# A change to a kernel

A Trainium2 kernel in raw Bass. Each change is traced through the code before it is run; then its result is given, and at the end why.

## The inputs

From the reference program:

~~~python
D_MODEL = 1024
BATCH = 1
SEQ = 256
DEPTH = 1
CONV_W = D_MODEL
CONV_K = 3
M_HEADS = 8
M_V = D_MODEL
M_DV = M_V // M_HEADS
M_DK = M_DV // 2
M_QK = M_HEADS * M_DK
QK_CONV_K = 4
CHUNK = 64
P_HEADS = 8
N_KEYS = 128
N_EXPERTS = N_KEYS * N_KEYS
P_TOPK = 16
P_DQ = 256
P_DKH = P_DQ // 2
P_BLOCK = 128
EPS = 1e-6
_IN_SIZES = (CONV_W, CONV_W, CONV_W, M_QK, M_QK, M_V, M_V, M_HEADS, M_HEADS, D_MODEL, D_MODEL)
IN_WIDTH = sum(_IN_SIZES)
SPLIT_IDX = tuple(int(s) for s in np.cumsum(_IN_SIZES)[:-1])
HEAD_DIM = 64
N_ATTN_HEADS = 8
ATTN_WIDTH = N_ATTN_HEADS * HEAD_DIM
LRU_WIDTH = D_MODEL - ATTN_WIDTH
N_LRU_BLOCKS = 8
LRU_BLOCK = LRU_WIDTH // N_LRU_BLOCKS
MIX_WIDTH = ATTN_WIDTH + LRU_WIDTH
IN_WIDTH_2 = 3 * ATTN_WIDTH + 2 * LRU_WIDTH
CONV_WIDTH = 4
LRU_C = 8.0
D_FF = 4 * D_MODEL
BLOCK_Q = 128
_drawn_inputs = setup_inputs
def setup_inputs(seed=0):
    out = dict(first_inputs(seed))
    for name, value in second_inputs(seed + 1).items():
        if name != "x":
            out[name + "_2"] = value
    return out
def setup_inputs(seed=0):
    import zlib
    import numpy as np
    out = dict(_drawn_inputs(seed))
    spreads = {}
    factors = {'norm1_pre': 2.814,
     'norm1_post': 3.609,
     'b_igate': 64.0,
     'mh_norm_w': 6.229,
     'norm2_post': 8.0,
     'norm1_g_2': 4.39,
     'conv_b_2': 6.39,
     'b_rg_2': 37.788,
     'b_ig_2': 31.492,
     'q_norm_g_2': 8.0,
     'k_norm_g_2': 8.0,
     'norm2_g_2': 9.342}
    for name, (base, spread) in spreads.items():
        noise = np.random.default_rng([zlib.crc32(name.encode()), seed]).standard_normal(out[name].shape)
        drawn = base * np.exp(spread * noise) if base else spread * noise
        out[name] = __import__('jax').numpy.asarray(drawn.astype(out[name].dtype))
    for name, factor in factors.items():
        out[name] = (out[name] * factor).astype(out[name].dtype)
    return out
~~~

## The kernel

This version passes the check below. Parts that the changes do not touch are left out, as marked.

~~~python
import numpy as np
import concourse.bass as bass
from concourse import mybir
from contextlib import ExitStack
f32 = mybir.dt.float32
bf16 = mybir.dt.bfloat16
f32r = mybir.dt.float32r
u32 = mybir.dt.uint32
ALU = mybir.AluOpType
AF = mybir.ActivationFunctionType
AX = mybir.AxisListType
EPS = 1e-6
NEG = -1.0e30
LOWEST = -3.4e38
T, D = 256, 1024
NS = 5
NB = 3
NG = 11
NGB = 8
H2 = [slice(0, 512), slice(512, 1024)]
# ... lines 21 to 24 left out
        self.now = None
    def inc(self, s=None, value=None):
        s = self.order if s is None else s
        self.counts[s.name] = self.counts.get(s.name, 0) + 1
        assert value is None or value == self.counts[s.name], (s.name, value, self.counts[s.name])
        self.now = (s, self.counts[s.name])
        return s, 1
# ... lines 32 to 79 left out
    at = {(name[0], 2 * name[1] + c): n for n, (name, i, c, kind) in enumerate(chunks)}
# ... lines 81 to 92 left out
    for i, (_, key, r0, c0, blocks, cols) in enumerate(LOADS):
# ... lines 94 to 99 left out
def build_program(nc, A, out):
    ctx = ExitStack()
    def sem(name):
        return ctx.enter_context(nc.semaphore(name))
    def sb(name, shape, dt=f32):
        return ctx.enter_context(nc.sbuf_tensor(name, shape, dt))
    loads, chunks = LOADS, CHUNKS
    load_at = {o[0]: i for i, o in enumerate(loads)}
    chunk_at = {}
    for n, (name, i, c, kind) in enumerate(chunks):
        chunk_at[(name[0], 2 * name[1] + c)] = n
    WQ0 = chunk_at["wq", 0]
# ... lines 112 to 115 left out
    s_x, s_p0, s_p1, s_gbias, s_if, s_bd, s_nb, s_n2, s_out = [sem("s_" + n) for n in (
        "x", "params0", "params1", "gate_bias", "w_if", "block_diag", "norm_bcast", "norms2", "out")]
    s_chunk, s_tr, s_ada0, s_adaR, s_gate, s_mlb, s_mlqk, s_mlo, s_score, s_comb, s_lgt, s_cum, s_val, s_lrug, s_first = [
        sem("s_" + n) for n in ("chunk", "transposed", "ada0_mm", "ada_mm", "gates_mm", "ml_bcast", "ml_qk", "ml_out",
                                "score_mm", "combine", "logits", "cums", "values", "lru_gates", "first_half")]
    (s_act, s_hi, s_fhi, s_nsq, s_nsd, s_cs, s_h, s_pad, s_silu, s_gx, s_v, s_mlw, s_hm, s_c, s_sig, s_sgm, s_sk, s_q,
     s_sct, s_ex, s_gelu, s_dg, s_lamx, s_v2, s_xl, s_rgt, s_w1, s_a2s, s_glg, s_relu) = [sem("s_" + n) for n in (
        "act", "hi", "feat_hi", "norm_sq", "norm_sd", "cs", "h_act", "pad", "silu", "gate_x", "v", "ml_w", "hm", "c",
        "sig", "sig_gm", "skeys", "q", "sct", "ex", "gelu", "dg", "lam_x", "v2", "xl", "lru_act", "w1", "a2_sqrt",
# ... lines 125 to 135 stand in the diff
        at = {}
        for name, n in steps:
            for i in range(n):
                at[name, i] = len(at) + 1
        return at
    TR = counted(("p0", 1), ("x", 4), ("gates", 1), ("p1", 1), ("hm", 8), ("sk", 4), ("h2", 4), ("h3", 4), ("qk2", 4),
                 ("h4", 4))
    FHI = counted(("h", 4), ("wif", 1), ("ya", 8), ("ym", 8), ("mix", 8), ("h2", 4), ("h3", 4), ("val_a", 4),
# ... lines 144 to 154 stand in the diff
    ROUTE_AT = [2 if 4 <= i < 16 else int(i >= 16 and i % 16 < 12 and i // 16 + 2 < 16) for i in range(256)]
    EXP_AFTER = {1: 1, 3: 2} | {4 * n + 1: n + 2 for n in range(1, 14)}
# ... lines 157 to 163 stand in the diff
    SLOT = [i % NS if i < I_WQ else (A0, A1)[(i - I_WQ) % 2] if i < I_Q2 else (I_WQ + i - I_Q2) % NS
# ... lines 165 to 171 left out
    xs = sb("xs", [128, 2, D])
    bc0 = sb("bc0", [128, D])
    bcs = sb("bcs", [128, 3, D])
    ident = sb("ident", [128, 128])
    masks = sb("masks", [128, 384])
# ... lines 177 to 182 left out
    sm = sb("sm", [128, 160])
    gb = sb("gb", [8, 2])
    tri = sb("tri", [128, 2, 128])
    warm = sb("warm", [128, 2])
# ... lines 187 to 189 left out
    banks = [ctx.enter_context(nc.psum_tensor(f"bank{i}", [128, 512], f32)) for i in range(8)]
    stage = ExitStack()
    def st(name, shape, dt=f32):
        return stage.enter_context(nc.sbuf_tensor(name, shape, dt))
    hh = st("hh", [128, 8, T], f32r)
    hl = st("hl", [128, 8, T], f32r)
# ... lines 196 to 214 left out
    hfh = feats.enter_context(nc.sbuf_tensor("hfh", [128, 8, T], f32r))
    hfl = feats.enter_context(nc.sbuf_tensor("hfl", [128, 8, T], f32r))
    h2t = st("h2t", [128, 2, D])
    qT = st("qT", [128, 2, T])
    skT = st("skT", [128, 16, 128])
    sct = st("sct", [128, 2, 4, 128])
    pk = st("pk", [128, 1088])
    rx = st("rx", [128, 3, 40])
    pku = st("pku", [128, 64], u32)
    ei = st("ei", [128, 2, 128], u32)
    za = st("za", [128, 2, 32])
# ... lines 226 to 228 left out
    xn3 = feats.enter_context(nc.sbuf_tensor("xn3", [128, 2, D], f32))
    mxh = st("mxh", [128, 8, T], f32r)
    mxl = st("mxl", [128, 8, T], f32r)
# ... lines 232 to 236 left out
    gl = st("gl", [128, 4, T])
# ... lines 238 to 252 left out
    bc = [bc0[:, :], bcs[:, 1, :], bcs[:, 0, :], bcs[:, 2, :]]
    aT, emT, dn, ssm, rsm = sm[:, 16:32], sm[:, 32:48], sm[:, 48:64], sm[:, 64:80], sm[:, 80:96]
    S1 = sm[:, 8:16]
    hm = xn[:, :, :].rearrange("p a (h c) -> p (a h) c", h=8)
    wbuf = [scr[:, 0:384], scr[:, 384:768]]
# ... lines 258 to 263 stand in the diff
    lam_s = [sm[:, 4 * i:4 * i + 4] for i in range(2, 7)]
    l3 = lam_s[3]
    s8 = sm[:, 128:160]
    sqb = mixT[:, 0:4, :].rearrange("p a b -> p (a b)")
    a2 = xlp[:, :, 0:256]
# ... lines 269 to 291 left out
        hi = whi[n % NB][:, :].rearrange("p (a b) -> p a b", a=v.shape[1])
        lo = wlo[n % NB][:, :].rearrange("p (a b) -> p a b", a=v.shape[1])
# ... lines 294 to 299 left out
    def tensor_program(e):
        o = Own(s_chunk)
        frees = [()] * 8
        def bank(b):
            for s, v in frees[b]:
                e.wait_ge(s, v)
            return banks[b]
# ... lines 307 to 310 left out
        def split_done(n):
            e.wait_ge(s_hi, n + 1)
            e.wait_ge(s_lov, n + 1)
            return chunk_of(n)[2:]
        def product(name, f, b, xh, xl_, by_k=None):
# ... lines 316 to 326 left out
        def part(name, j, c, two, xh, xl_, start, stop, by_k=None, first=None):
            n = chunk_at[name, 2 * j + c]
            hi, lo = split_done(n)
            for a in range(2):
                s_ = slice(128 * a, 128 * a + 128)
                for kk in range(2):
                    k = 4 * j + 2 * c + kk
                    if by_k:
                        by_k(k)
                    e.matmul(two[a][:, :], xh[:, k, s_], hi[:, kk, :], start=start and kk == 0, stop=False)
                    e.matmul(two[a][:, :], xh[:, k, s_], lo[:, kk, :], start=False, stop=False)
                    r = e.matmul(two[a][:, :], xl_[:, k, s_], hi[:, kk, :], start=False, stop=stop and kk == 1)
                if a == 0 and first:
                    r.then_inc(*o.inc(s_first, first))
            r.then_inc(*o.inc(s_chunk, n + 1))
        def token_product(name, b0, b1, xh, xl_, by_k=None, first=None):
# ... lines 343 to 348 stand in the diff
        e.wait_ge(s_p0, 16 * len(P0))
        transposes(banks[7], [rows0[0:120, :]], 120, "p0", 0)
        frees[7] = ((s_pc, 1),)
        pb = banks[6]
# ... lines 353 to 374 left out
        frees[6] = ((s_S1, 1),)
# ... lines 376 to 392 left out
        frees[6] = ((s_gpre, 1),)
        token_product("v0", 4, 5, hh, hl)
        frees[4], frees[5] = ((s_v, 1),), ((s_v, 2),)
        token_product("v1", 0, 1, hh, hl)
        frees[0], frees[1] = ((s_v, 3),), ((s_v, 4),)
        pb = bank(7)
# ... lines 399 to 405 left out
        frees[7] = ((s_cols, 1),)
        e.wait_ge(s_p1, 16 * (len(P1) + 4))
        transposes(bank(6), [rows1[0:82, :]], 82, "p1", 0)
        frees[6] = ((s_pc, 2),)
# ... lines 410 to 490 left out
        def mix_ready(k):
# ... lines 492 to 500 stand in the diff
            pb = bank((2, 3, 6, 7)[g])
            transposes(pb, [slot(n)[:, 4 * g + f, :] for f in range(4)], 128, "sk", g)
            frees[(2, 3, 6, 7)[g]] = ((s_sk, g + 1),)
        def half_scores(h, a, pb, at):
            for c in range(2):
                r = e.matmul(pb[:, at + 128 * c:at + 128 * c + 128], qT[:, c, 128 * a:128 * a + 128],
                             skT[:, 2 * h + c, :], start=True, stop=True)
            return r
        def scores(h):
# ... lines 510 to 513 left out
            frees[3] = ((s_sct, SC_DONE[h, 1]),)
        def twice(v):
            return v.unsqueeze(1).to_broadcast([128, 2, 128])
# ... lines 517 to 534 stand in the diff
            q = bank(c)[:, 0:256].rearrange("p (r t) -> p r t", r=2)
            for k in range(8):
                e.wait_ge(s_fhi, FHI["h2", k // 4])
# ... lines 538 to 558 stand in the diff
                e.wait_ge(s_dg, i + 1)
# ... lines 560 to 597 stand in the diff
        token_product("v2", 6, 7, hfh, hfl)
        frees[6], frees[7] = ((s_v2, 1),), ((s_v2, 2),)
# ... lines 600 to 658 left out
        logits(1)
# ... lines 660 to 666 stand in the diff
                e.wait_ge(s_flp, FLP["lru", (k - 4) // 2])
            else:
                e.wait_ge(s_fhi, FHI["val_a", 2 * k + 1] if k < 2 else FHI["val_b", 2 * k - 3])
                e.wait_ge(s_flv, FLV["val", 2 * k + 1])
        wp = [[bank(0), bank(1)], [bank(2), bank(3)]]
# ... lines 672 to 674 left out
        wp_parts(0, False, True)
# ... lines 676 to 686 stand in the diff
            for a in range(2):
                e.wait_ge(s_fhi, FHI["h4", 2 * a + g])
                e.wait_ge(s_flv, FLV["h4", 2 * a + g])
# ... lines 690 to 693 left out
        for g in range(32):
            hi, lo = split_done(chunk_at["dn", g])
# ... lines 696 to 709 left out
    def scalar_program(e):
        o = Own(s_act)
        def hi(n):
            i, v, h, _ = chunk_of(n)
            e.wait_ge(*arrived(i))
            if n >= NB:
                e.wait_ge(s_chunk, n - NB + 1)
            e.activation(h, v, AF.Copy).then_inc(*o.inc(s_hi, n + 1))
# ... lines 718 to 722 left out
        def load_sqrt():
            e.wait_ge(s_id, 1)
            e.wait_ge(*o.now)
            e.activation(warm[:, 1:2], warm[:, 0:1], AF.Sqrt).then_inc(*o.inc())
# ... lines 727 to 732 stand in the diff
                         AF.Copy).then_inc(*o.inc(s_fhi, FHI[mark, 2 * a + g]))
# ... lines 734 to 826 left out
        for f in range(8):
# ... lines 828 to 830 left out
            e.activation(hh[:, f, :], mix[:, f, :], AF.Copy).then_inc(*o.inc(s_fhi, FHI["mix", f]))
        for i in range(4):
            taken("wo0", i)
# ... lines 834 to 870 stand in the diff
                         AF.Copy).then_inc(*o.inc(s_sk, g + 1))
        tokens_square(0)
# ... lines 873 to 883 stand in the diff
        e.activation(lam_s[0], lam, AF.Abs).then_inc(*o.inc(s_lamx, 1))
        e.wait_ge(s_lamx, 1)
        e.activation(lam_s[1], lam_s[0], AF.Exp, scale=-1.0).then_inc(*o.inc(s_lamx, 2))
        e.wait_ge(s_lamx, 2)
        e.activation(lam_s[3], lam_s[1], AF.Ln, bias=1.0).then_inc(*o.inc(s_lamx, 3))
        route_exp(0)
# ... lines 890 to 896 stand in the diff
            e.wait_ge(s_score, SC_DONE[h, 1])
            e.activation(sct[:, h % 2, :, :], banks[3][:, :].rearrange("p (a b) -> p a b", a=4), AF.Copy).then_inc(
                *o.inc(s_sct, SC_DONE[h, 1]))
# ... lines 900 to 903 left out
        def gelu(g):
            n, c = g // 4, 4 * (g % 4)
            e.wait_ge(s_dot, 4 * g + 4)
            if n >= 2 and c == 0:
                e.wait_ge(s_dg, 16 * n - 16)
# ... lines 909 to 939 stand in the diff
                if g in EXP_AFTER:
                    route_exp(EXP_AFTER[g])
                if q == 1 and n < 12:
# ... lines 943 to 956 stand in the diff
            hi(WQ0 + 19 + m)
        for wi, nm in enumerate(("q2", "k2")):
# ... lines 959 to 1006 left out
        e.activation(a2, a2, AF.Sqrt, scale=-1.0).then_inc(*o.inc(s_a2s, 1))
# ... lines 1008 to 1023 left out
        load_sqrt()
# ... lines 1025 to 1037 stand in the diff
            if g >= 3:
# ... lines 1039 to 1045 left out
    def vector_program(e):
        o = Own(s_vec)
        def lo(n):
            _, v, h, l = chunk_of(n)
            e.wait_ge(s_hi, n + 1)
            e.tensor_tensor(l, v, h.bitcast(f32), ALU.subtract).then_inc(*o.inc(s_lov, n + 1))
# ... lines 1052 to 1056 left out
        def var(r, ssq, count, *mark):
            e.tensor_scalar(r, ssq, 1.0 / count, EPS, ALU.mult, ALU.add).then_inc(*o.inc(s_var, NORM[mark]))
# ... lines 1059 to 1064 stand in the diff
            e.tensor_tensor(hfl[s_], pb[:, :].rearrange("p (k t) -> p k t", k=4), hfh[s_].bitcast(f32),
                            ALU.subtract).then_inc(*o.inc(s_flv, FLV[mark, 2 * a + g]))
        def conv(dst, src, w, c, taps, s, bias=None):
# ... lines 1068 to 1297 left out
        for i in range(4):
            for m in ahead(chunk_at["wo0", i]):
                lo(m)
# ... lines 1301 to 1329 stand in the diff
            features_lo(0, g, banks[(6, 7)[g]], "h2")
        output_norm(1)
        lo(WQ0 + 2)
        tokens_norm(1)
        def route(n):
# ... lines 1335 to 1338 left out
            v1, scv, nmax = p[:, 1024:1056], rx[:, n % 3, 0:16], rx[:, n % 3, 32:33]
# ... lines 1340 to 1348 stand in the diff
                e.max(va, s).then_inc(*o.inc())
# ... lines 1350 to 1396 left out
            e.scalar_tensor_tensor(out=ei[:, a, 16 * h:16 * h + 16], in0=e12[:, 0:16], scalar=128.0, in1=e12[:, 16:32],
                                   op0=ALU.mult, op1=ALU.add).then_inc(*o.inc(s_ei, n + 1))
        def dot(i):
            n, row = i // 16, expert_rows(i)[:, 0:1024]
            if i % 16 == 0 and n >= 2:
                e.wait_ge(s_wgt, 4 * n - 4)
            e.wait_ge(*landed(i))
            e.tensor_tensor_reduce(row, row, h2t[:, ITS[n][0], :], 1.0, 0.0, ALU.mult, ALU.add,
                                   za[:, n % 2, i % 16:i % 16 + 1]).then_inc(*o.inc(s_dot, i + 1))
        def weight(g):
            n, c = g // 4, 4 * (g % 4)
            p, av = rx[:, n % 3, :], za[:, n % 2, 16 + c:20 + c]
            if c == 0:
                e.wait_ge(s_ex, n + 1)
                e.reciprocal(p[:, 33:34], p[:, 33:34]).then_inc(*o.inc())
                e.wait_ge(*o.now)
# ... lines 1413 to 1428 stand in the diff
            e.tensor_scalar(l2, l1, 1.0, None, ALU.add).then_inc(*o.inc(s_lamv, 1))
# ... lines 1430 to 1444 left out
        for _ in route(0):
# ... lines 1446 to 1451 stand in the diff
            for _ in range(ROUTE_AT[i]):
                if next(rt, rt) is rt and n_rt < 15:
                    n_rt += 1
# ... lines 1455 to 1475 stand in the diff
            if wi:
# ... lines 1477 to 1554 left out
        for i in range(2):
            s_ = slice(2 * i, 2 * i + 2)
            e.tensor_tensor(tmp[:, s_, :], tmp[:, s_, :], gl[:, s_, :], ALU.mult).then_inc(*o.inc(s_lrum, i + 1))
        for i in range(2):
            s_, m_ = slice(2 * i, 2 * i + 2), slice(4 + 2 * i, 6 + 2 * i)
# ... lines 1560 to 1563 left out
        for n in range(4):
            lo(chunk_at["wp0", 2] + n + 2)
        values_lo(1)
# ... lines 1567 to 1586 stand in the diff
            e.tensor_tensor(gl_[:, g, :], rl[:, g % 3, :], gh[:, g, :].bitcast(f32), ALU.subtract).then_inc(
# ... lines 1588 to 1632 left out
        for r0, src in P1:
# ... lines 1634 to 1665 left out
        first = {i: n for n, (_, i, c, _) in reversed(list(enumerate(chunks))) if c == 0}
# ... lines 1667 to 1677 left out
        for r0, src in P0:
# ... lines 1679 to 1723 left out
~~~

## The check

Each version is built for the chip and then run in the instruction-level simulator with its race detector on. The run must end, and the outputs must be finite and agree with the reference within bounds. A version can fail by a data race, a semaphore race, a deadlock, NaN or inf, wrong values, a read of memory that it has not written, or a refusal by the build. The simulator fills memory that was never written with NaN and refuses most reads of bytes that still belong to an earlier tile.

## Change 1, to the kernel above

~~~diff
--- before.py
+++ after.py
@@ -125,11 +125,11 @@
         "gl_gelu", "relu")]
     (s_vec, s_lov, s_flv, s_pc, s_acc, s_var, s_nrm, s_S1, s_hv, s_conv, s_gpre, s_gr, s_cols, s_mlW, s_mlS, s_den,
      s_accR, s_adab, s_u, s_ya, s_m1, s_mix, s_x1, s_y1, s_ei, s_dot, s_wgt, s_lamv, s_lam, s_qkt, s_xlc, s_qk2,
-     s_idb, s_clip, s_spl, s_la, s_a2, s_lin, s_gl, s_lrum, s_x3, s_gsq, s_xo, s_nmax, s_nbr, s_h2s) = [sem("s_" + n) for n in (
+     s_idb, s_clip, s_spl, s_la, s_a2, s_lin, s_gl, s_lrum, s_gsq, s_xo, s_nmax, s_nbr, s_h2s, s_hu, s_rd) = [sem("s_" + n) for n in (
         "vec", "lo_vec", "feat_lo", "params", "ada0_acc", "var", "normed", "S1", "h_vec", "conv", "gate_pre",
         "gate_rows", "gate_cols", "ml_W", "ml_S", "den", "ada_acc", "ada_bc", "u", "ya", "m1", "mix", "x1", "y1n",
         "ei", "dot", "wgt", "lam_v", "lam", "qk_t", "xl_conv", "qkT2", "ident_b", "logit_clip", "softplus", "log_a",
-        "a2", "lru_in", "gl", "lru_mul", "x3", "g_sq", "xo", "neg_max", "norm_bcast_read", "h2_scaled")]
+        "a2", "lru_in", "gl", "lru_mul", "g_sq", "xo", "neg_max", "norm_bcast_read", "h2_done", "h_gained", "rstd_diag")]
     s_pool, s_flp, s_id, s_const, s_wbd, s_iu = [sem("s_" + n) for n in (
         "pool", "mix_lo", "ident", "consts", "wbd0", "iu")]
     def counted(*steps):
@@ -144,11 +144,15 @@
                   ("lru", 2), ("val_b", 4), ("h4", 4), ("g", 32))
     FLV = counted(("h", 4), ("h2", 4), ("h3", 4), ("val", 8), ("h4", 4))
     FLP = counted(("wif", 1), ("ya", 8), ("ym", 8), ("mix", 8), ("lru", 2), ("g", 32))
-    NORM = counted(("x", 2), ("hm", 1), ("y1", 1), ("h2", 1), ("y1b", 1), ("h2b", 1), ("y2", 1), ("h3", 1), ("y2b", 1), ("h3b", 1), ("q2", 2),
+    NORM = counted(("x", 2), ("hm", 1), ("y1", 2), ("h2", 2), ("y2a", 1), ("h3a", 1), ("y2b", 1), ("h3b", 1), ("q2", 2),
                    ("k2", 2), ("h4", 2))
-    NORM |= {("y1", 1): NORM["y1b", 0], ("h2", 1): NORM["h2b", 0]}
-    SQ = counted(("x", 2), ("y1", 4), ("h2", 2), ("y2", 2), ("h3", 1), ("y2b", 2), ("h3b", 1), ("q2", 2), ("k2", 2),
+    SQ = counted(("x", 2), ("y1", 4), ("h2", 4), ("y2a", 2), ("h3a", 2), ("y2b", 2), ("h3b", 2), ("q2", 2), ("k2", 2),
                  ("h4", 4))
+    NORM |= {(m, a): NORM[m + "ab"[a], 0] for m in ("y2", "h3") for a in range(2)}
+    SQ |= {(m, 2 * a + j): SQ[m + "ab"[a], j] for m in ("y2", "h3") for a in range(2) for j in range(2)}
+    for table in (TR, FHI, FLV):
+        table |= {("h4", 2 * a + g): table["h4", 0] + 2 * g + a for g in (1, 0) for a in (1, 0)}
+    FIRST = counted(("wo1", 1), ("q", 2), ("y2", 1), ("wp", 1))
     W1 = counted(("exp", 1), ("ln", 1), ("w", 4), ("exp1", 1), ("ln1", 1), ("w1", 4))
     W1 |= {("exp", 1): W1["exp1", 0], ("ln", 1): W1["ln1", 0]} | {("w", 4 + h): W1["w1", h] for h in range(4)}
     VAL_BANK = [2, 3, 2, 3, 4, 5, 6, 7]
@@ -157,7 +161,8 @@
     def landed(i):
         return s_gath[i % NG], 16 * (i // NG + 1)
     Q_DONE = {(0, 0): 2, (0, 1): 4} | {(h, a): 2 * h + 4 for h in range(1, 8) for a in range(2)}
-    SC_DONE = {(0, 0): 1, (0, 1): 2} | {(h, a): h + 2 for h in range(1, 8) for a in range(2)}
+    SC_DONE = {(0, 0): 2, (0, 1): 3} | {(h, a): h + 3 for h in range(1, 8) for a in range(2)}
+    NORM_AT = (244, 245, 248, 249, 252)
     I_WQ, I_Q2 = load_at["wq", 0], load_at["q2", 0]
     A0, A1 = I_WQ % NS, (I_WQ + 1) % NS
     UV_SLOTS = [(I_WQ + 2 + j) % NS for j in range(3)]
@@ -258,6 +263,10 @@
     sbuf_ = [scr[:, 768:1152], scr[:, 1152:1536]]
     sq = scr[:, 1536:1664]
     m1 = pad[:, :, 0:256]
+    ys = [[sm[:, 120 + 4 * a + i:121 + 4 * a + i] for i in range(4)] for a in range(2)]
+    hs = [[sm[:, 96 + 4 * a + i:97 + 4 * a + i] for i in range(4)] for a in range(2)]
+    rd = [masks[:, 128 * a:128 * a + 128] for a in range(2)]
+    junks = [pk[:, 512 * j:512 * j + 512] for j in range(2)]
     mix = qkT
     jk = cg[:, :, :].rearrange("p a b -> p (a b)")
     jks = [jk[:, 0:1024], jk[:, 1024:2048]]
@@ -343,6 +352,12 @@
             two = [bank(b0), bank(b1)]
             for i in range(4):
                 part(name, i // 2, i % 2, two, xh, xl_, i == 0, i == 3, by_k, first if i == 3 else None)
+        def scaled_features(a, src, pb, g, mark, shifted=False):
+            for i in range(4):
+                k = 4 * g + i
+                r = e.matmul(pb[:, 128 * i:128 * i + 128], src[:, 128 * k:128 * k + 128], rd[a], start=not shifted,
+                             stop=not shifted or i == 3, skip_group_check=shifted)
+            r.then_inc(*o.inc(s_tr, TR[mark, 2 * a + g]))
         def feature_half(src, pb, g, *mark):
             transposes(pb, [src[:, 128 * k:128 * k + 128] for k in range(4 * g, 4 * g + 4)], 128, *mark)
         e.wait_ge(s_id, 1)
@@ -492,9 +507,9 @@
             e.wait_ge(s_fhi, FHI["mix", k])
             e.wait_ge(s_flp, FLP["mix", k])
         token_product("wo0", 4, 5, hh, hl, mix_ready)
-        token_product("wo1", 0, 1, hh, hl, first=1)
-        frees[4], frees[0] = ((s_y1, 1),), ((s_y1, 2),)
-        frees[5], frees[1] = ((s_y1, 3),), ((s_y1, 4),)
+        token_product("wo1", 0, 1, hh, hl, first=FIRST["wo1", 0])
+        for i, b in enumerate((4, 5, 0, 1)):
+            frees[b] = ((s_y1, i + 1), (s_nsq, SQ["y1", i]))
         n = load_at["sk", 0]
         e.wait_ge(*arrived(n))
         for g in range(4):
@@ -517,18 +532,36 @@
         def query(g):
             product("wq", g, g % 3, hfh, hfl)
             frees[g % 3] = ((s_q, g + 3),)
+        def shifts(two):
+            e.wait_ge(s_adab, 4)
+            for g in range(2):
+                pb = bank(two[g])
+                for i in range(4):
+                    k = 4 * g + i
+                    e.matmul(pb[:, 128 * i:128 * i + 128], bcs[:, 1, 128 * k:128 * k + 128], ident[:, :], start=i == 0,
+                             stop=False, skip_group_check=True)
         def features(a, two):
             for g in range(2):
-                pb = bank(two[g])
-                e.wait_ge(s_h2s, 2 * a + g + 1)
-                feature_half(h2t[:, a, :], pb, g, "h2", 2 * a + g)
+                e.wait_ge(s_hu, 2 * a + g + 1)
+                e.wait_ge(s_rd, a + 1)
+                scaled_features(a, h2t[:, a, :], banks[two[g]], g, "h2", True)
                 frees[two[g]] = ((s_flv, FLV["h2", 2 * a + g]),)
-        def scores_of_first(a):
-            pb = bank(2 + a)
+        def first_scores(c, b):
+            pb = bank(b)
             e.wait_ge(s_sk, 4)
-            e.wait_ge(s_q, Q_DONE[0, a])
-            half_scores(0, a, pb, 0).then_inc(*o.inc(s_score, a + 1))
-            frees[2 + a] = ((s_sct, a + 1),)
+            e.wait_ge(s_q, 1 + c)
+            e.matmul(pb[:, 0:128], qT[:, c, 0:128], skT[:, c, :], start=True, stop=True).then_inc(*o.inc(s_score, 1 + c))
+            frees[b] = ((s_sct, 1 + c),)
+        def keep_busy(pb, xh, n):
+            for _ in range(n):
+                e.matmul(pb[:, 0:256], xh[:, 0, 0:128], xh[:, 0, :], start=True, stop=True)
+        shifts((6, 7))
+        pb = bank(3)
+        e.wait_ge(s_y1, 3)
+        keep_busy(pb, hh, 6)
+        for i in range(2):
+            e.wait_ge(s_x1, i + 1)
+            keep_busy(pb, hh, 6)
         features(0, (6, 7))
         for c in range(2):
             hi, lo = split_done(WQ0 + c)
@@ -538,21 +571,34 @@
                 e.wait_ge(s_flv, FLV["h2", k // 4])
                 e.matmul(q, hi[:, k, :], twice(hfh[:, k, 0:128]), start=k == 0, stop=False)
                 e.matmul(q, hi[:, k, :], twice(hfl[:, k, 0:128]), start=False, stop=False)
+            if c:
+                first_scores(0, 2)
             for k in range(8):
                 r = e.matmul(q, lo[:, k, :], twice(hfh[:, k, 0:128]), start=False, stop=k == 7)
-            r.then_inc(*o.inc(s_first, 2 + c))
+            r.then_inc(*o.inc(s_first, FIRST["q", c]))
             frees[c] = ((s_q, 1 + c),)
-        scores_of_first(0)
+        shifts((4, 5))
+        first_scores(1, 3)
         features(1, (4, 5))
         for f in range(2):
             e.wait_ge(s_fhi, FHI["h2", 3])
             e.wait_ge(s_flv, FLV["h2", 3])
             query(f)
-        scores_of_first(1)
+        pb = bank(2)
+        e.wait_ge(s_q, Q_DONE[0, 1])
+        half_scores(0, 1, pb, 0).then_inc(*o.inc(s_score, SC_DONE[0, 1]))
+        frees[2] = ((s_sct, SC_DONE[0, 1]),)
         query(2)
         query(3)
         scores(1)
         acc = [[bank(4 + 2 * a + j) for j in range(2)] for a in range(2)]
+        def block_features(a, two):
+            for g in range(2):
+                pb = bank(two[g])
+                e.wait_ge(s_hu, 4 + 2 * a + g + 1)
+                e.wait_ge(s_rd, 2 + a + 1)
+                scaled_features(a, h2t[:, a, :], pb, g, "h3")
+                frees[two[g]] = ((s_flv, FLV["h3", 2 * a + g]),)
         for n, (a, h) in enumerate(ITS):
             for k in range(16):
                 i = 16 * n + k
@@ -560,38 +606,42 @@
                 for j in range(2):
                     r = e.matmul(acc[a][j][:, :], dg[:, i % 4, :], expert_rows(i)[:, 1024 + 512 * j:1536 + 512 * j],
                                  start=h == 0 and k == 0, stop=h == 7 and k == 15)
+                    if i == 255 and j == 0:
+                        r.then_inc(*o.inc(s_first, FIRST["y2", 0]))
                 r.then_inc(*o.inc(s_comb, i + 1))
                 if k == 3 and n < 12:
                     query(4 + n)
                 if k == 7 and n < 12 and n % 2:
                     scores(2 + n // 2)
-                if i == 251 or i == 255:
-                    a_ = int(i == 255)
-                    frees[4 + 2 * a_], frees[5 + 2 * a_] = ((s_y1, 5 + 2 * a_),), ((s_y1, 6 + 2 * a_),)
-                    for g in range(2):
-                        pb = bank(2 * a_ + g)
-                        e.wait_ge(s_x3, 2 * a_ + g + 1)
-                        feature_half(h2t[:, a_, :], pb, g, "h3", 2 * a_ + g)
-                        frees[2 * a_ + g] = ((s_flv, FLV["h3", 2 * a_ + g]),)
+                if i == 247:
+                    block_features(0, (0, 1))
+        for a in range(2):
+            for j in range(2):
+                frees[4 + 2 * a + j] = ((s_y1, 5 + 2 * a + j), (s_nsq, SQ["y2", 2 * a + j]))
         two = [bank(0), bank(1)]
         cs_ = []
-        for i0, i1 in ((0, 3), (3, 4)):
+        def q2_half(a, i0, i1):
+            for g in range(2):
+                e.wait_ge(s_fhi, FHI["h3", 2 * a + g])
+                e.wait_ge(s_flv, FLV["h3", 2 * a + g])
+            s_ = slice(128 * a, 128 * a + 128)
             for i in range(i0, i1):
-                cs_.append(split_done(chunk_at["q2", i]))
-            for a in range(2):
-                for g in range(2):
-                    e.wait_ge(s_fhi, FHI["h3", 2 * a + g])
-                    e.wait_ge(s_flv, FLV["h3", 2 * a + g])
-                s_ = slice(128 * a, 128 * a + 128)
-                for i in range(i0, i1):
-                    hi, lo = cs_[i]
-                    for kk in range(2):
-                        k = 2 * i + kk
-                        e.matmul(two[a][:, :], hfh[:, k, s_], hi[:, kk, :], start=k == 0, stop=False)
-                        e.matmul(two[a][:, :], hfh[:, k, s_], lo[:, kk, :], start=False, stop=False)
-                        r = e.matmul(two[a][:, :], hfl[:, k, s_], hi[:, kk, :], start=False, stop=k == 7)
-                    if a:
-                        r.then_inc(*o.inc(s_chunk, chunk_at["q2", i] + 1))
+                hi, lo = cs_[i]
+                for kk in range(2):
+                    k = 2 * i + kk
+                    e.matmul(two[a][:, :], hfh[:, k, s_], hi[:, kk, :], start=k == 0, stop=False)
+                    e.matmul(two[a][:, :], hfh[:, k, s_], lo[:, kk, :], start=False, stop=False)
+                    r = e.matmul(two[a][:, :], hfl[:, k, s_], hi[:, kk, :], start=False, stop=k == 7)
+                if a:
+                    r.then_inc(*o.inc(s_chunk, chunk_at["q2", i] + 1))
+        for i in range(3):
+            cs_.append(split_done(chunk_at["q2", i]))
+        q2_half(0, 0, 3)
+        block_features(1, (2, 3))
+        q2_half(1, 0, 3)
+        cs_.append(split_done(chunk_at["q2", 3]))
+        for a in range(2):
+            q2_half(a, 3, 4)
         frees[0], frees[1] = ((s_qkt, 1),), ((s_qkt, 2),)
         token_product("k2", 2, 3, hfh, hfl)
         frees[2], frees[3] = ((s_qkt, 3),), ((s_qkt, 4),)
@@ -660,7 +710,8 @@
         def wp_parts(j, start, stop):
             for c in range(2):
                 for half in range(2):
-                    part(f"wp{c}", j, half, wp[c], mxh, mxl, start and half == 0, stop and half == 1, mx_ready)
+                    part(f"wp{c}", j, half, wp[c], mxh, mxl, start and half == 0, stop and half == 1, mx_ready,
+                         FIRST["wp", 0] if c and stop and half else None)
         def mx_ready(k):
             if k >= 4:
                 e.wait_ge(s_fhi, FHI["lru", (k - 4) // 2])
@@ -676,11 +727,15 @@
         for c in range(2):
             for a in range(2):
                 frees[2 * c + a] = ((s_gsq, 2 * c + a + 1),)
-        for a in range(2):
-            for g in range(2):
+        for i in range(2):
+            e.wait_ge(s_gsq, 3 + i)
+            keep_busy(bank(0), mxh, 8)
+        for g in range(2):
+            for a in range(2):
                 pb = bank(4 + 2 * a + g)
-                e.wait_ge(s_x3, 4 + 2 * a + g + 1)
-                feature_half(xn3[:, a, :], pb, g, "h4", 2 * a + g)
+                e.wait_ge(s_hu, 8 + 2 * g + a + 1)
+                e.wait_ge(s_rd, 4 + a + 1)
+                scaled_features(a, xn3[:, a, :], pb, g, "h4")
                 frees[4 + 2 * a + g] = ((s_flv, FLV["h4", 2 * a + g]),)
         def h4_ready(k):
             g = k // 4
@@ -727,6 +782,12 @@
         def sqrt(r, *mark):
             e.wait_ge(s_var, NORM[mark])
             e.activation(r, r, AF.Sqrt).then_inc(*o.inc(s_nsd, NORM[mark]))
+        def root(sums, *mark):
+            e.wait_ge(s_var, NORM[mark])
+            e.wait_ge(*o.now)
+            e.activation(sums[2], sums[1], AF.Sqrt, scale=1.0 / 1024, bias=sums[3]).then_inc(*o.inc(s_nsd, NORM[mark]))
+        def square(junk, src, total, mark, i):
+            e.activation(junk, src, AF.Square, accum_out=total).then_inc(*o.inc(s_nsq, SQ[mark, i]))
         def features_hi(a, g, pb, mark):
             e.wait_ge(s_tr, TR[mark, 2 * a + g])
             e.activation(hfh[:, 4 * g:4 * g + 4, 128 * a:128 * a + 128], pb[:, :].rearrange("p (k t) -> p k t", k=4),
@@ -834,37 +895,31 @@
         e.wait_ge(s_sgm, 8)
         e.wait_ge(s_mix, 8)
         for a in range(2):
-            e.activation(jks[a][:, H2[0]], banks[4 + a][:, :], AF.Square, accum_out=sm[:, 120 + 4 * a:121 + 4 * a]).then_inc(
-                *o.inc(s_nsq, SQ["y1", a]))
+            square(h2t[:, a, H2[0]], banks[4 + a][:, :], ys[a][0], "y1", a)
         for i in range(4):
             for m in ahead(chunk_at["wo1", i]):
                 hi(m)
         def output_square(a):
-            e.activation(jks[a][:, H2[1]], banks[a][:, :], AF.Square, accum_out=sm[:, 121 + 4 * a:122 + 4 * a]).then_inc(
-                *o.inc(s_nsq, SQ["y1", 2 + a]))
+            square(h2t[:, a, H2[1]], banks[a][:, :], ys[a][1], "y1", 2 + a)
+            root(ys[a], "y1", a)
         def tokens_square(a):
-            e.wait_ge(s_x1, 1 + a)
-            e.activation(h2t[:, a, :], xs[:, a, :], AF.Square, accum_out=sm[:, a:a + 1]).then_inc(*o.inc(s_nsq, SQ["h2", a]))
-            sqrt(sm[:, 2 + a:3 + a], "h2", a)
+            for j in range(2):
+                e.wait_ge(s_x1, 2 * a + j + 1)
+                square(jks[a][:, H2[j]], xs[:, a, H2[j]], hs[a][j], "h2", 2 * a + j)
+            root(hs[a], "h2", a)
         def first_query(a, c):
             s_ = slice(128 * a, 128 * a + 128)
-            e.wait_ge(s_chunk, WQ0 + c + 1) if a else e.wait_ge(s_first, 2 + c)
+            e.wait_ge(s_chunk, WQ0 + c + 1) if a else e.wait_ge(s_first, FIRST["q", c])
             e.activation(qT[:, c, s_], banks[c][:, s_], AF.Copy).then_inc(*o.inc(s_q, 2 * a + c + 1))
-        def first_scores(a):
-            e.wait_ge(s_score, a + 1)
-            e.activation(sct[:, 0, 2 * a:2 * a + 2, :], banks[2 + a][:, 0:256].rearrange("p (a b) -> p a b", a=2),
-                         AF.Copy).then_inc(*o.inc(s_sct, a + 1))
         def route_exp(n):
             p = rx[:, n % 3, :]
             e.wait_ge(s_nmax, n + 1)
             e.activation(p[:, 16:32], p[:, 0:16], AF.Exp, bias=p[:, 32:33], accum_out=p[:, 33:34]).then_inc(
                 *o.inc(s_ex, n + 1))
-        e.wait_ge(s_first, 1)
+        e.wait_ge(s_first, FIRST["wo1", 0])
         output_square(0)
-        sqrt(sm[:, 122:123], "y1", 0)
         e.wait_ge(s_chunk, WQ0)
         output_square(1)
-        e.wait_ge(*o.now)
         for g in range(4):
             e.wait_ge(s_tr, TR["sk", g])
             e.activation(skT[:, 4 * g:4 * g + 4, :], banks[(2, 3, 6, 7)[g]][:, :].rearrange("p (a b) -> p a b", a=4),
@@ -873,11 +928,11 @@
         hi(WQ0 + 2)
         for g in range(2):
             features_hi(0, g, banks[(6, 7)[g]], "h2")
-        sqrt(sm[:, 126:127], "y1", 1)
         tokens_square(1)
         for c in range(2):
             first_query(0, c)
-        first_scores(0)
+            e.wait_ge(s_score, c + 1)
+            e.activation(sct[:, 0, c, :], banks[2 + c][:, 0:128], AF.Copy).then_inc(*o.inc(s_sct, c + 1))
         for g in range(2):
             features_hi(1, g, banks[(4, 5)[g]], "h2")
         e.wait_ge(s_pc, 2)
@@ -890,7 +945,9 @@
         first_query(1, 0)
         hi(WQ0 + 3)
         first_query(1, 1)
-        first_scores(1)
+        e.wait_ge(s_score, SC_DONE[0, 1])
+        e.activation(sct[:, 0, 2:4, :], banks[2][:, 0:256].rearrange("p (a b) -> p a b", a=2), AF.Copy).then_inc(
+            *o.inc(s_sct, SC_DONE[0, 1]))
         def scores(h):
             if h >= 2:
                 e.wait_ge(s_ei, 2 * h - 2)
@@ -909,31 +966,43 @@
             e.activation(za[:, n % 2, 16 + c:20 + c], za[:, n % 2, c:c + 4], AF.Gelu_apprx_tanh).then_inc(
                 *o.inc(s_gelu, g + 1))
         def diagonal(i):
-            if i % 4 == 0:
-                e.wait_ge(s_wgt, i // 4 + 1)
+            if i % 4 == 0 or i > 252:
+                e.wait_ge(s_wgt, i // 4 + 1 if i < 252 else i - 252 + 64)
             if i >= 4:
                 e.wait_ge(s_comb, i - 3)
             e.activation(dg[:, i % 4, :], ident[:, :], AF.Copy,
                          scale=za[:, i // 16 % 2, 16 + i % 16:17 + i % 16]).then_inc(*o.inc(s_dg, i + 1))
-        def experts_norm(a):
-            e.wait_ge(s_comb, 240 + 16 * a)
+        def last_gelu(c):
+            e.wait_ge(s_dot, 252 + c + 1)
+            e.activation(za[:, 1, 28 + c:29 + c], za[:, 1, 12 + c:13 + c], AF.Gelu_apprx_tanh).then_inc(
+                *o.inc(s_gelu, 63 + c + 1))
+        def load_gelu():
+            e.wait_ge(*o.now)
+            e.activation(warm[:, 1:2], warm[:, 0:1], AF.Gelu_apprx_tanh).then_inc(*o.inc())
+        def experts_square(a):
+            e.wait_ge(s_ei, 16)
             for j in range(2):
-                e.activation(h2t[:, a, H2[j]], banks[4 + 2 * a + j][:, :], AF.Square,
-                             accum_out=sm[:, 120 + 4 * a + j:121 + 4 * a + j]).then_inc(
-                    *o.inc(s_nsq, SQ[("y2", "y2b")[a], j]))
-            sqrt(sm[:, 122 + 4 * a:123 + 4 * a], ("y2", "y2b")[a], 0)
-            e.wait_ge(s_x1, 3 + a)
-            e.activation(h2t[:, a, :], xs[:, a, :], AF.Square, accum_out=sm[:, a:a + 1]).then_inc(
-                *o.inc(s_nsq, SQ[("h3", "h3b")[a], 0]))
-            sqrt(sm[:, 2 + a:3 + a], ("h3", "h3b")[a], 0)
+                e.wait_ge(s_comb, 240) if a == 0 else e.wait_ge(s_first, FIRST["y2", 0]) if j == 0 else e.wait_ge(s_comb, 256)
+                square(junks[j], banks[4 + 2 * a + j][:, :], ys[a][j], "y2", 2 * a + j)
+            root(ys[a], "y2", a)
+        def block_square(a):
+            for j in range(2):
+                e.wait_ge(s_x1, 4 + 2 * a + j + 1)
+                square(junks[j], xs[:, a, H2[j]], hs[a][j], "h3", 2 * a + j)
+            root(hs[a], "h3", a)
         query(2)
         query(3)
         scores(1)
         for n in range(16):
-            if n < 12:
+            if n < 15:
                 hi(WQ0 + 4 + n)
             for q in range(4):
                 g = 4 * n + q
+                if g == 63:
+                    for i in range(252, 256):
+                        last_gelu(i - 252)
+                        diagonal(i)
+                    break
                 gelu(g)
                 for i in range(4 * g, 4 * g + 4):
                     diagonal(i)
@@ -943,14 +1012,20 @@
                     query(4 + n)
                 if q == 2 and n < 12 and n % 2:
                     scores(2 + n // 2)
+                if g == 60:
+                    load_sqrt()
+                    experts_square(0)
+                    load_gelu()
                 if g == 61:
-                    experts_norm(0)
-        for g in range(2):
-            features_hi(0, g, banks[g], "h3")
-        for m in range(3):
-            hi(WQ0 + 16 + m)
+                    load_sqrt()
+                    block_square(0)
+                    load_gelu()
+                if g == 62:
+                    for f in range(2):
+                        features_hi(0, f, banks[f], "h3")
         load_sqrt()
-        experts_norm(1)
+        experts_square(1)
+        block_square(1)
         for g in range(2):
             features_hi(1, g, banks[2 + g], "h3")
         for m in range(3):
@@ -1025,13 +1100,14 @@
         values(1)
         for n in range(4):
             hi(chunk_at["wp0", 0] + n + 2)
-        for a in range(2):
-            for j in range(2):
+        for j in range(2):
+            for a in range(2):
                 e.wait_ge(s_gsq, 2 * j + a + 1)
-                e.activation(xn3[:, a, H2[j]], xs[:, a, H2[j]], AF.Square,
-                             accum_out=sm[:, 2 * j + a:2 * j + a + 1]).then_inc(*o.inc(s_nsq, SQ["h4", 2 * a + j]))
-            sqrt(sm[:, 2 + a:3 + a], "h4", a)
-            for g in range(2):
+                square(sqb[:, 512 * a:512 * a + 512], xs[:, a, H2[j]], hs[a][j], "h4", 2 * j + a)
+                if j:
+                    root(hs[a], "h4", a)
+        for g in range(2):
+            for a in range(2):
                 features_hi(a, g, banks[4 + 2 * a + g], "h4")
         for g in range(32):
             taken("up", g)
@@ -1059,6 +1135,20 @@
             e.wait_ge(s_nsd, NORM[mark])
             e.reciprocal(r, r).then_inc(*o.inc())
             e.wait_ge(*o.now)
+        def root_bias(sums, mark, a, first):
+            e.wait_ge(s_nsq, first)
+            e.tensor_scalar(sums[3], sums[0], 1.0 / 1024, EPS, ALU.mult, ALU.add).then_inc(*o.inc(s_var, NORM[mark, a]))
+        def rstd(sums, mark, a):
+            e.wait_ge(s_nsd, NORM[mark, a])
+            e.reciprocal(sums[2], sums[2]).then_inc(*o.inc())
+            e.wait_ge(*o.now)
+        def gained(out, src, gain, s):
+            e.tensor_tensor(out, src, gain, ALU.mult).then_inc(*o.inc(s))
+        def add_normed(a, j, z):
+            e.scalar_tensor_tensor(out=xs[:, a, H2[j]], in0=z, scalar=ys[a][2], in1=xs[:, a, H2[j]], op0=ALU.mult,
+                                   op1=ALU.add).then_inc(*o.inc(s_x1))
+        def diagonal(a):
+            e.tensor_scalar(rd[a], ident[:, :], hs[a][2], None, ALU.mult).then_inc(*o.inc(s_rd))
         def features_lo(a, g, pb, mark):
             s_ = (slice(None), slice(4 * g, 4 * g + 4), slice(128 * a, 128 * a + 128))
             e.wait_ge(s_fhi, FHI[mark, 2 * a + g])
@@ -1301,29 +1391,30 @@
         for i in range(4):
             for m in ahead(chunk_at["wo1", i]):
                 lo(m)
-        def normed_add(a, mark, pair, gain, junk, at):
-            r = sm[:, 122 + 4 * a:123 + 4 * a]
-            e.tensor_tensor(r, sm[:, 120 + 4 * a:121 + 4 * a], sm[:, 121 + 4 * a:122 + 4 * a], ALU.add).then_inc(*o.inc())
-            e.wait_ge(*o.now)
-            var(r, r, 1024.0, *mark)
+            if i < 2:
+                e.wait_ge(s_chunk, chunk_at["wo0", 3] + 1)
+                e.wait_ge(*o.now)
+                gained(jks[i][:, H2[0]], banks[4 + i][:, :], bc[0][:, H2[0]], s_y1)
+        for a in range(2):
+            root_bias(ys[a], "y1", a, SQ["y1", a])
+        def output_norm(a):
+            e.wait_ge(s_chunk, WQ0) if a else e.wait_ge(s_first, FIRST["wo1", 0])
+            gained(jks[a][:, H2[1]], banks[a][:, :], bc[0][:, H2[1]], s_y1)
+            rstd(ys[a], "y1", a)
             for j in range(2):
-                e.scalar_tensor_tensor(out=junk[:, H2[j]], in0=pair[j][:, :], scalar=r, in1=gain[:, H2[j]], op0=ALU.mult,
-                                       op1=ALU.mult).then_inc(*o.inc(s_y1))
-            e.wait_ge(*o.now)
-            e.tensor_tensor(xs[:, a, :], xs[:, a, :], junk, ALU.add).then_inc(*o.inc(s_x1, at))
-        def output_norm(a):
-            e.wait_ge(s_nsq, SQ["y1", 2 + a])
-            normed_add(a, ("y1", a), (banks[4 + a], banks[a]), bc[0], jks[a], 1 + a)
+                add_normed(a, j, jks[a][:, H2[j]])
         def tokens_norm(a):
-            e.wait_ge(s_nsq, SQ["h2", a])
-            r = sm[:, 2 + a:3 + a]
-            var(r, sm[:, a:a + 1], 1024.0, "h2", a)
+            e.wait_ge(*o.now)
+            gained(h2t[:, a, H2[0]], xs[:, a, H2[0]], bcs[:, 0, H2[0]], s_hu)
+            root_bias(hs[a], "h2", a, SQ["h2", 2 * a])
+            gained(h2t[:, a, H2[1]], xs[:, a, H2[1]], bcs[:, 0, H2[1]], s_hu)
+            rstd(hs[a], "h2", a)
+            diagonal(a)
+        def tokens_done(a):
             for j in range(2):
-                o_ = h2t[:, a, H2[j]]
-                e.scalar_tensor_tensor(out=o_, in0=xs[:, a, H2[j]], scalar=r, in1=bcs[:, 0, H2[j]], op0=ALU.mult,
-                                       op1=ALU.mult).then_inc(*o.inc())
-                e.wait_ge(*o.now)
-                e.tensor_tensor(o_, o_, bcs[:, 1, H2[j]], ALU.add).then_inc(*o.inc(s_h2s, 2 * a + j + 1))
+                e.wait_ge(s_tr, TR["h2", 2 * a + j])
+                e.scalar_tensor_tensor(out=h2t[:, a, H2[j]], in0=h2t[:, a, H2[j]], scalar=hs[a][2], in1=bcs[:, 1, H2[j]],
+                                       op0=ALU.mult, op1=ALU.add).then_inc(*o.inc(s_h2s))
         output_norm(0)
         tokens_norm(0)
         for g in range(2):
@@ -1340,9 +1431,11 @@
             e12, ix = p[:, 1056:1088], iu[:, 48:64]
             if n >= 3:
                 e.wait_ge(s_wgt, 4 * n - 8)
-            e.wait_ge(s_sct, SC_DONE[h, a])
+            e.wait_ge(s_sct, SC_DONE[h, a] if n else 1)
             e.wait_ge(*o.now)
             for c in range(2):
+                if c and n == 0:
+                    e.wait_ge(s_sct, 2)
                 s = sct[:, h % 2, 2 * a + c, :]
                 va, vb = v1[:, 16 * c:16 * c + 8], v1[:, 16 * c + 8:16 * c + 16]
                 m2 = s2nd[:, 128 * c:128 * c + 128]
@@ -1413,16 +1506,42 @@
             e.wait_ge(s_gelu, g + 1)
             e.scalar_tensor_tensor(out=av, in0=av, scalar=p[:, 33:34], in1=p[:, 16 + c:20 + c], op0=ALU.mult,
                                    op1=ALU.mult).then_inc(*o.inc(s_wgt, g + 1))
+        def last_weight(c):
+            av = za[:, 1, 28 + c:29 + c]
+            e.wait_ge(s_gelu, 63 + c + 1)
+            e.scalar_tensor_tensor(out=av, in0=av, scalar=rx[:, 0, 33:34], in1=rx[:, 0, 28 + c:29 + c], op0=ALU.mult,
+                                   op1=ALU.mult).then_inc(*o.inc(s_wgt, 63 + c + 1))
         def experts_norm(a):
-            e.wait_ge(s_nsq, SQ[("y2", "y2b")[a], 1])
-            normed_add(a, (("y2", "y2b")[a], 0), [banks[4 + 2 * a + j] for j in range(2)], bcs[:, 2, :], h2t[:, a, :], 3 + a)
+            for j in range(2):
+                e.wait_ge(s_comb, 240) if a == 0 else e.wait_ge(s_first, FIRST["y2", 0]) if j == 0 else e.wait_ge(s_comb, 256)
+                e.wait_ge(*o.now)
+                gained(h2t[:, a, H2[j]], banks[4 + 2 * a + j][:, :], bcs[:, 2, H2[j]], s_y1)
+                if a and j == 0:
+                    root_bias(ys[a], "y2", a, SQ["y2", 2 * a])
+            z = o.now
+            yield
+            if a == 0:
+                root_bias(ys[a], "y2", a, SQ["y2", 2 * a])
+            rstd(ys[a], "y2", a)
+            e.wait_ge(*z)
+            for j in range(2):
+                add_normed(a, j, h2t[:, a, H2[j]])
+            x = o.now
+            yield
             e.wait_ge(s_n2, 32)
-            e.wait_ge(s_nsq, SQ[("h3", "h3b")[a], 0])
-            r = sm[:, 2 + a:3 + a]
-            var(r, sm[:, a:a + 1], 1024.0, ("h3", "h3b")[a], 0)
-            for j in range(2):
-                e.scalar_tensor_tensor(out=h2t[:, a, H2[j]], in0=xs[:, a, H2[j]], scalar=r, in1=bcs[:, 0, H2[j]],
-                                       op0=ALU.mult, op1=ALU.mult).then_inc(*o.inc(s_x3, 2 * a + j + 1))
+            e.wait_ge(*x)
+            gained(h2t[:, a, H2[0]], xs[:, a, H2[0]], bcs[:, 0, H2[0]], s_hu)
+            if a:
+                root_bias(hs[a], "h3", a, SQ["h3", 2 * a])
+            gained(h2t[:, a, H2[1]], xs[:, a, H2[1]], bcs[:, 0, H2[1]], s_hu)
+            yield
+            if a == 0:
+                root_bias(hs[a], "h3", a, SQ["h3", 2 * a])
+            rstd(hs[a], "h3", a)
+            diagonal(a)
+            yield
+            for g in range(2):
+                features_lo(a, g, banks[2 * a + g], "h3")
         def lru_rate():
             l0, l1, l2, _, l4 = lam_s
             e.wait_ge(s_lamx, 3)
@@ -1446,6 +1565,9 @@
             pass
         for g in range(2):
             features_lo(1, g, banks[(4, 5)[g]], "h2")
+        for a in range(2):
+            tokens_done(a)
+        norm0 = experts_norm(0)
         rt, n_rt = route(1), 1
         for i in range(256):
             dot(i)
@@ -1455,21 +1577,18 @@
                     rt = route(n_rt)
             if i == 1:
                 lo(WQ0 + 3)
-            if i % 16 == 4 and i < 192:
+            if i % 16 == 4 and i < 240:
                 lo(WQ0 + 4 + i // 16)
-            if i % 4 == 3:
+            if i >= 252:
+                last_weight(i - 252)
+            elif i % 4 == 3:
                 weight(i // 4)
             if i == 233:
                 lru_rate()
-            if i == 247:
-                experts_norm(0)
-        for g in range(2):
-            features_lo(0, g, banks[g], "h3")
-        for m in range(3):
-            lo(WQ0 + 16 + m)
-        experts_norm(1)
-        for g in range(2):
-            features_lo(1, g, banks[2 + g], "h3")
+            if i in NORM_AT:
+                next(norm0, None)
+        for _ in experts_norm(1):
+            pass
         for m in range(3):
             lo(WQ0 + 19 + m)
         for wi, nm in enumerate(("q2", "k2")):
@@ -1567,20 +1686,21 @@
         for n in range(4):
             lo(chunk_at["wp0", 0] + n + 2)
         for j in range(2):
-            e.wait_ge(s_chunk, chunk_at[f"wp{j}", 1] + 1)
             for a in range(2):
+                last = chunk_at[f"wp{j}", 1] + 1
+                e.wait_ge(s_first, FIRST["wp", 0]) if j and a == 0 else e.wait_ge(s_chunk, last)
                 e.tensor_tensor(xs[:, a, H2[j]], xs[:, a, H2[j]], banks[2 * j + a][:, :], ALU.add).then_inc(
                     *o.inc(s_gsq, 2 * j + a + 1))
+            e.wait_ge(*o.now)
+            for a in range(2):
+                gained(xn3[:, a, H2[j]], xs[:, a, H2[j]], bcs[:, 1, H2[j]], s_hu)
+                if j == 0:
+                    root_bias(hs[a], "h4", a, SQ["h4", a])
         for a in range(2):
-            e.wait_ge(s_nsq, SQ["h4", 2 * a + 1])
-            r = sm[:, 2 + a:3 + a]
-            e.tensor_tensor(r, sm[:, a:a + 1], r, ALU.add).then_inc(*o.inc())
-            e.wait_ge(*o.now)
-            var(r, r, 1024.0, "h4", a)
-            for j in range(2):
-                e.scalar_tensor_tensor(out=xn3[:, a, H2[j]], in0=xs[:, a, H2[j]], scalar=r, in1=bcs[:, 1, H2[j]],
-                                       op0=ALU.mult, op1=ALU.mult).then_inc(*o.inc(s_x3, 5 + 2 * a + j))
-            for g in range(2):
+            rstd(hs[a], "h4", a)
+            diagonal(a)
+        for g in range(2):
+            for a in range(2):
                 features_lo(a, g, banks[4 + 2 * a + g], "h4")
         def square_lo(g):
             e.wait_ge(s_fhi, FHI["g", g])
~~~

### Trace

1. Hunks in order.
   - Semaphores: `s_x3` goes; `s_hu` and `s_rd` arrive.
   - Tables: NORM, SQ, FIRST, the h4 remap, SC_DONE and NORM_AT change.
   - Views: `ys`, `hs` (in `sm`), `rd` (`masks[:, 0:256]`) and `junks` (`pk`).
   - PE: `scaled_features`, `shifts` (banks 6,7 then 4,5), `first_scores` (banks 2,3), `keep_busy` (banks 3,0), `block_features`, `q2_half`, and FIRST marks.
   - ACT: `root`, `square`, split norms, `last_gelu`.
   - DVE: `root_bias`, `rstd`, `gained`, `add_normed`, `diagonal`, `tokens_done`, `experts_norm` as a generator, `last_weight`, and h4 reordered.

2. Do the new counters agree? `s_hu` rises 1,2 and 3,4 for h2, 5,6 and 7,8 for h3, then 9..12 for h4 with j outer. PE waits for `2a+g+1`, `4+2a+g+1` and `8+2g+a+1`: equal. `s_rd` runs 1..6 against waits 1,2 / 3,4 / 5,6. `s_x1` runs 1..8; ACT waits for `2a+j+1` and `4+2a+j+1`. FIRST gives wo1=1, q=2,3, y2=4, wp=5, and PE raises them in that order. The counts agree.

3. The h4 remap: the comprehension is built before `|=` stores it, so `table["h4", 0]` is the base. Key `2a+g` maps to base+2g+a, and the loops run g outer, a inner on PE, ACT and DVE. It closes.

4. NORM and SQ order. DVE raises `s_var` for y1 0, y1 1, h2 0, h2 1, y2a, h3a, y2b, h3b. ACT roots follow the same list. `root` computes sqrt(s1/1024 + (s0/1024 + EPS)), with `e.wait_ge(*o.now)` covering s1. Values are right.

5. Is the transpose with scale legal and right? The output is src[t,f]·rd[t,t], both fp32. For h2, `shifts` starts only at i=0, so the other three column blocks find cleared bits and overwrite. The scaled product with `start=False` then adds, as the Trainium skill's PSUM page describes. Shift plus scaled gain is the wanted value.

6. First scores: could PE and ACT lock? PE at c=1 runs `first_scores(0, 2)`, which needs `s_q` 1. ACT gives it after `s_first` 2, already raised at c=0. ACT then waits for `s_score` 1, copies, and waits for `s_first` 3, which PE raises after the lo products. `first_scores(1, 3)` needs `s_q` 2. ACT's earlier `tokens_square(1)` needs only DVE's `output_norm(1)` and `tokens_norm(1)`, both ahead of `route(0)`. No cycle. Half scores use count 3, and `scores(1)` uses 4.

7. Tail of the expert loop. At i=244 DVE multiplies banks 4 and 5 after `s_comb` 240. At 245 it waits for ACT's root, which ACT reaches after g=60, needing weight 61 (given at i=243). At 248 and 249 the pattern repeats with g=61. At i=252, `last_weight(0)` waits for `s_gelu` 64, and ACT needs `s_dot` 253, just raised. Features h3 then follow ACT's g=62 copies. At i=255 `last_weight(3)` waits for gelu 67 = 63+3+1. This part runs through.

8. `junks` in `pk`: ACT waits for `s_ei` 16, after the last printed route operation, so routing no longer uses those bytes. Reuse between squares is separated by `root`'s own wait.

9. `masks` overwritten by `rd`: would a later reader want the old mask? The readers of `masks` are left out, so nothing is decided.

10. `keep_busy`: bank 3 waits for `s_sk` 2, bank 0 for `s_gsq` 1. Each write is start and stop with later users on PE in order. `hh` and `mxh` were complete for the preceding products.

11. Concurrent reads of one bank. ACT runs `square(h2t[:, a, H2[0]], banks[4 + a][:, :], ...)`. DVE runs `gained(jks[i][:, H2[0]], banks[4 + i][:, :], ...)` after `wo0`'s last chunk. No line orders the two, and the freeing tuple `((s_y1, i + 1), (s_nsq, SQ["y1", i]))` shows they are independent. The removed code waited for `s_nsq` first. The same occurs for bank 6 after `s_first` 4. The skill's PSUM page says that two engines reading one bank × quadrant at once collide, reads against reads included. Whether the simulator reports a read pair is not printed, but on the chip this is a conflict.

12. `tokens_done` and what follows. It writes `h2t[:, a, H2[j]]` with `.then_inc(*o.inc(s_h2s))`, waiting before each only for `s_tr`. Against PE the order is good: TR h2 shows that the raw half and `bcs[:, 1]` have been read. Against ACT's junk squares it is good too, since `rstd` of y1 comes earlier.

13. Next reader on DVE: after `tokens_done(1)` come `norm0 = experts_norm(0)` and `rt = route(1)`, generators whose bodies have not started. Then comes `dot(0)`. Its guard `i % 16 == 0 and n >= 2` is false for n=0, so its only wait is `landed(0)`, that is `s_gath[0]` ≥ 16. It reads `h2t[:, ITS[0][0], :]`. `route(0)` consumes scores of (h 0, a 0), so this is the token half a=0.

14. Does any wait imply `s_h2s` 2 before that read? The gather depends on indices whose `s_ei` 1 was raised in `route(0)`, before `tokens_done`. TR h2 counts 3 and 4 come from PE, which never waits for `s_h2s` in the printed lines. No printed `e.wait_ge(*o.now)` stands between. In the old code the final `h2t` write passed through PE's wait for `s_h2s`, then TR, FHI and `features_lo`, so DVE had an implied completion. That chain is gone.

15. Could program order on DVE suffice? Two other `scalar_tensor_tensor` instructions lie between for a=0. The skill's VectorE page says that DRAIN does not make a same-engine read-after-write safe, though it measures one intervening op as enough on silicon. The program elsewhere waits for `o.now` before such reads, as in `rstd` and `tokens_norm`, and no such wait stands here, so a detector counting semaphores would find this pair unordered. Later dots are covered through gelu and weight.

16. h4 end: `s_first` 5 frees bank 2 for DVE while PE fills bank 3. `sqb` is written only after `s_gsq`, behind all wp products. Good.

17. Weighing: counts, arithmetic and wait cycles hold. Two unordered accesses remain: the ACT/DVE pair on banks 4 and 5, met first, and the `h2t` write read by `dot(0)` without a completion wait. Both point to a data race. The doubt is whether the detector counts either. The forecast is a data race.

Verdict before the run: it fails with a data race (chance of passing: 40 in 100).

### Result

The version failed with a data race.

~~~text
PsumBankConflict: PSUM bank conflict (core 0): Activation READ(bank0) and the earlier DVE READ(bank0) both use PSUM bank 0, partitions 0-31, and nothing orders them: the earlier instruction is DVE instruction #399 and engine Activation is only synchronized with DVE instructions through #393.
Prior Instruction I-9538 : DVE TensorTensor wait:S[s_first_half]>=1 out=[dt.float32@cg_set+512:[[2048, 128], [1, 512]]] in=[dt.float32@bank0_set:[[512, 128], [1, 512]], dt.float32@bc0_set+512:[[1024, 128], [1, 512]]] op=AluOpType.mult  update:S[s_y1n]++1
Current Instruction I-7124 : ACT Activation wait:S[s_first_half]>=1 out=[dt.float32@h2t_set+512:[[2048, 128], [1, 512]], dt.float32@sm_set+121:[[160, 128], [1, 1]]] in=[dt.float32@bank0_set:[[512, 128], [1, 512]], 0, 1, 0] func=ActivationFunctionType.Square  update:S[s_norm_sq]++1
~~~

## Trying a fix

Step 11 has the mechanism, but names banks 4, 5 and 6; the message names bank 0. DVE's TensorTensor (#399, I-9538) is `gained` in `output_norm(0)`; Activation's Square (I-7124) is `output_square(0)`. Both wait only for `s_first` 1, while Activation has seen DVE through #393. The added `gained` line set this off: the removed `output_norm` waited for `s_nsq` before touching the bank. A repair must order each pair of reads. The wait fits before DVE's read, because ACT's square precedes its `root` and needs nothing from that multiply. Bank 1 and the `y2` banks 4 to 7 have the same slip; banks 4 and 5 of `y1` are likely ordered through `lo`, but get the wait too. Steps 14 and 15's unwaited `h2t` write before `dot(0)` is mended as well.

~~~diff
--- before.py
+++ after.py
@@ -1395,4 +1395,5 @@
                 e.wait_ge(s_chunk, chunk_at["wo0", 3] + 1)
                 e.wait_ge(*o.now)
+                e.wait_ge(s_nsq, SQ["y1", i])
                 gained(jks[i][:, H2[0]], banks[4 + i][:, :], bc[0][:, H2[0]], s_y1)
         for a in range(2):
@@ -1400,4 +1401,5 @@
         def output_norm(a):
             e.wait_ge(s_chunk, WQ0) if a else e.wait_ge(s_first, FIRST["wo1", 0])
+            e.wait_ge(s_nsq, SQ["y1", 2 + a])
             gained(jks[a][:, H2[1]], banks[a][:, :], bc[0][:, H2[1]], s_y1)
             rstd(ys[a], "y1", a)
@@ -1516,4 +1518,5 @@
                 e.wait_ge(s_comb, 240) if a == 0 else e.wait_ge(s_first, FIRST["y2", 0]) if j == 0 else e.wait_ge(s_comb, 256)
                 e.wait_ge(*o.now)
+                e.wait_ge(s_nsq, SQ["y2", 2 * a + j])
                 gained(h2t[:, a, H2[j]], banks[4 + 2 * a + j][:, :], bcs[:, 2, H2[j]], s_y1)
                 if a and j == 0:
@@ -1568,4 +1571,5 @@
         for a in range(2):
             tokens_done(a)
+        e.wait_ge(*o.now)
         norm0 = experts_norm(0)
         rt, n_rt = route(1), 1
~~~

Each multiply out of a normed bank now follows the square that reads it, and no count changes. The new waits could lock only if a square needed DVE's later work: at i=244 ACT needs weight 61, given at i=243, and both squares precede `root`, which alone waits for `root_bias`. The `h2t` writes complete before `dot(0)`. The remaining risk is a hidden second fault: left-out readers of `masks`, `pk` or the `sm` columns. Chance of passing: 66 in 100.

The patched version passed the check.

The pass confirms the cure: on bank 0 and the `y2` banks 4 to 7 the wait on `s_nsq` puts the multiply after the square, and that overlap is given up. Bank 1 did not have the same slip. Before `output_norm(1)`, DVE has run `rstd(hs[0], "h2", 0)` in `tokens_norm(0)`, whose wait on `s_nsd` is met only by an ACT `root` issued after the square of bank 1. The wait added for bank 1 is therefore redundant. The patched version was not run on a chip. The wait on banks 4 and 5 of `y1` rests on a guess at the left-out `ahead` and may be redundant. No run tested that hunk, the `y2` hunk or the `h2t` wait alone.

## Why change 1 failed

The deciding rule is that two engines released by one PE increment are not ordered against each other, and that two reads of one PSUM bank × quadrant still need an order. It comes from the message and agrees with the Trainium skill's PSUM page: such reads collide, with an error status and mostly wrong data for the readers. Before the change, the wait on `SQ["y1", 2 + a]` at the head of `output_norm` protected these lines. A chip is harmed whenever the two reads overlap (not run).

The trace in hindsight. Step 11 decided it, though it named banks 4, 5 and 6, not bank 0.

Step 11, "No line orders the two": DVE's `lo(m)` waits for `s_hi` from ACT's `hi(m)`, which is issued after both squares, so banks 4 and 5 are likely ordered there; `ahead` is left out. The freeing tuple proves nothing either way.

Step 17, "met first": the message met bank 0 first. The doubt whether the simulator reports a read pair is settled.

Steps 14 and 15, on `h2t` read by `dot(0)`: no run reported that pair. The patched version closes it with `e.wait_ge(*o.now)` before `norm0 = experts_norm(0)`. Step 9 stayed open on left-out lines; the pass shows no fault there.

Step 15, "Later dots are covered through gelu and weight": this fails for `dot(1)` to `dot(3)`. They run before `weight(0)`, which comes after `dot(3)`, and no printed wait of the failing version before them covers `s_h2s`. In the patched version the wait before `dot(0)` covers them as well.

Step 16, "behind all wp products": the first square into `sqb` waits only for `s_gsq` 1, which DVE raises after the last `wp0` chunk, while PE may still be running the `wp1` products. The printed products read `mxh` and `mxl`, and the step gives no other reason why the write is safe.

To carry over. When a change lets DVE read a PSUM bank on the producer's semaphore instead of after ACT's own read of it, check each such bank for a wait, direct or through a chain of other waits, that orders the two readers, since two reads of one bank × quadrant also collide.
